# A change to a kernel

A Trainium2 kernel in Tile for eight cores. Each change is traced through the code before it is run; then its result is given, and at the end why.

## The inputs

From the reference program:

~~~python
D_MODEL = 1024
BATCH = 1
SEQ = 1024
DEPTH = 1
GRID_W = 64
CTX_LEN = 256
MLSTM_HEADS = 8
MLSTM_DH = 128
MLSTM_W = MLSTM_HEADS * MLSTM_DH
MLSTM_CHUNK = 64
GLA_HEADS = 4
GLA_DK_HEAD = 128
GLA_DV_HEAD = 256
GLA_DK = GLA_HEADS * GLA_DK_HEAD
GLA_DV = GLA_HEADS * GLA_DV_HEAD
GLA_RANK = 16
GLA_TAU = 16.0
GLA_CHUNK = 16
D_FF = 2816
ALPHA = (2.0 * DEPTH) ** 0.25
BETA = (8.0 * DEPTH) ** -0.25
EPS = 1e-5
SPLITS = (MLSTM_W, MLSTM_W, MLSTM_W, MLSTM_W, 4 * MLSTM_HEADS, GLA_DK, GLA_DK, GLA_DV, GLA_DV, 2 * GLA_RANK, D_MODEL, D_MODEL)
N_IN = sum(SPLITS)
kernel_name = 'hybrid_mlstm_gla_convglu_prefix'
_first_inputs = setup_float32
_narrow_inputs = setup_float32
~~~

The reference program's inputs, by name, type and shape, before any split over the cores:

~~~text
x: bfloat16 [1, 1024, 1024]
c: bfloat16 [1, 1024]
ctx: bfloat16 [1, 256, 1024]
c_ctx: bfloat16 [1024]
w_mod: bfloat16 [1, 1024, 6144]
b_mod: bfloat16 [1, 6144]
w_in: bfloat16 [1, 1024, 9280]
b_in: bfloat16 [1, 9280]
conv_qk: bfloat16 [1, 3, 2048]
gla_gate_w_fwd: bfloat16 [1, 16, 512]
gla_gate_b_fwd: bfloat16 [1, 512]
gla_gate_w_bwd: bfloat16 [1, 16, 512]
gla_gate_b_bwd: bfloat16 [1, 512]
mlstm_norm_g: bfloat16 [1, 1024]
gla_norm_g: bfloat16 [1, 1024]
w_branch_mlstm: bfloat16 [1, 1024, 1024]
w_branch_gla: bfloat16 [1, 1024, 1024]
w_out: bfloat16 [1, 1024, 1024]
ln1_g: bfloat16 [1, 1024]
ln1_b: bfloat16 [1, 1024]
w_up: bfloat16 [1, 1024, 5632]
b_up: bfloat16 [1, 5632]
ffn_conv_w: bfloat16 [1, 3, 3, 2816]
ffn_conv_b: bfloat16 [1, 2816]
w_down: bfloat16 [1, 2816, 1024]
b_down: bfloat16 [1, 1024]
ln2_g: bfloat16 [1, 1024]
ln2_b: bfloat16 [1, 1024]
~~~

## The kernel

This version passes the check below. Parts that the changes do not touch are left out, as marked.

~~~python
import numpy as np
import ml_dtypes
import concourse.bass as bass
from concourse import mybir
from concourse.libnrt import PhysicalAddress, get_dma_mask_from_physical, logical_to_physical_core_id
BF = mybir.dt.bfloat16
F32 = mybir.dt.float32
U8 = mybir.dt.uint8
U16 = mybir.dt.uint16
AF = mybir.ActivationFunctionType
OP = mybir.AluOpType
ALL = [list(range(8))]
ALPHA = 2.0 ** 0.25
EPS = 1e-5
BFNP = ml_dtypes.bfloat16
def input_shard_spec():
    return {}
def _tables():
    eye = np.eye(128, dtype=np.float32)
    rev = eye[::-1].copy()
    s = np.arange(128)[:, None]
    t = np.arange(128)[None, :]
# ... lines 23 to 30 left out
    for L in (4, 8):
        masks.append(((s // (2 * L) == t // (2 * L)) & (s % (2 * L) < L) & (t % (2 * L) >= L)).astype(np.uint16))
    r2 = np.stack([eye, rev]).astype(BFNP)
    ltri = np.zeros((128, 128), np.float32)
# ... lines 35 to 48 left out
def kernel(tc, ins, outs):
# ... lines 50 to 54 left out
    V, S, G, T, D = nc.vector, nc.scalar, nc.gpsimd, nc.tensor, nc.sync
# ... lines 56 to 64 left out
    def lim(v, hi):
        return nc.s_assert_within(v, 0, hi, skip_runtime_bounds_check_because=why)
# ... lines 67 to 76 left out
    NEUTRAL = (AF.Copy, AF.Identity, AF.Square, AF.Abs)
    ep = {"pre": None, "cur": []}
    nosync = mybir.DependencyInfo(mybir.DependencyClass.NoSync, mybir.DependencyReason.DATA)
    def after(a, b):
        tc.add_manual_dep(a.ins, b.ins.name, nosync, reason="order")
    class InOrder:
        engines = []
        def __init__(self, eng):
            self.eng, self.on, self.last = eng, False, None
            InOrder.engines.append(self)
        def __getattr__(self, name):
            f = getattr(self.eng, name)
            if name not in ("matmul", "activation", "tensor_tensor", "tensor_scalar", "scalar_tensor_tensor", "tensor_copy", "reciprocal", "bn_stats", "bn_aggr"):
                return f
            def call(*args, **kw):
                i = f(*args, **kw)
                if self.on:
                    if self.last is not None:
                        after(i, self.last)
                    self.last = i
                return i
            return call
    def in_order(on):
        for e in InOrder.engines:
            e.on, e.last = on, None
    InOrder.engines = []
    V, S, G, T = InOrder(nc.vector), InOrder(nc.scalar), InOrder(nc.gpsimd), InOrder(nc.tensor)
    def epoch(name):
        p = S.preload_act_table_set(name)
        for i in ep["cur"]:
            after(p, i)
        if ep["pre"] is not None:
            after(p, ep["pre"])
        ep["pre"], ep["cur"] = p, []
    def act(out, in_, func, **kw):
        i = S.activation(out=out, in_=in_, func=func, **kw)
        if func not in NEUTRAL:
            after(i, ep["pre"])
            ep["cur"].append(i)
        return i
    from contextlib import ExitStack
    with ExitStack() as es:
        keep = es.enter_context(tc.sbuf_pool(name="keep", bufs=1))
        pp = es.enter_context(tc.psum_pool(name="pp", bufs=1))
        cnt = [0]
        BUFS = {"A": 3, "M": 3, "B": 2}
        stream = ["any"]
        def bank(shape, dt=F32):
            cnt[0] += 1
            t = stream[0] if stream[0] != "any" else "AMBAMBAM"[cnt[0] % 8]
            return pp.tile(shape, dt, tag=t, bufs=BUFS[t], name=f"bank{cnt[0]}")
        def tl(pool, shape, dt, name, **kw):
            return pool.tile(shape, dt, name=name, **kw)
        ph1 = ExitStack()
        p1 = ph1.enter_context(tc.sbuf_pool(name="p1", bufs=1))
        def x2(shape, name, dt=BF):
            return tl(p1, shape, dt, name, tag="xc", bufs=11)
        def w4(shape, name, dt=F32):
            return tl(p1, shape, dt, name, tag="w4", bufs=2)
        def w2(shape, name):
            return tl(p1, shape, BF, name, tag="w2", bufs=6)
        def scr(shape, name):
            return tl(p1, shape, F32, name, tag="scr", bufs=1)
        def chunked(src, n0, n):
            return src[:, n0:n0 + n].rearrange("(k p) n -> p k n", p=128) if isinstance(n0, int) else src[:, bass.ds(n0, n)].rearrange("(k p) n -> p k n", p=128)
# ... lines 142 to 153 left out
        D.dma_start(out=cb[:, 0:2, :].rearrange("p a f -> p (a f)"), in_=cb_d[:, 0:256])
        ident, jrev = cb[:, 0, :], cb[:, 1, :]
        rmat = tl(keep, [128, 128], BF, "rmat")
        D.dma_start(out=rmat[:], in_=r2_d[bass.ds(dr, 1), :, :].rearrange("a p f -> (a p) f"))
        NV = 420
# ... lines 159 to 169 left out
        for c in range(10):
# ... lines 171 to 174 left out
            else:
                blk = D.snap(dr * (7 - 2 * (c - 2)) + (c - 2))
                D.dma_start(out=x_c[:], in_=ins["x"][0, bass.ds(blk * 128, 128), :])
            xc.append(x_c)
        gw = tl(p1, [34, 128], BF, "gw")
        D.dma_start(out=gw[0:16, :], in_=ins["gla_gate_w_fwd"][0, :, bass.ds(hh * 128, 128)])
# ... lines 181 to 195 left out
        wm2 = tl(p1, [128, 8, 4, 128], BF, "wm2", tag="w8")
        for i, g in enumerate((3, 4, 2, 5)):
            D.dma_start(out=wm2[:, :, i, :], in_=chunked(w_mod[0], pid * 128 + 1024 * g, 128))
        scb = x2([128, 8, 128], "scb")
        wo = x2([128, 8, 128], "wo")
        def wfull(src, name):
            r = []
            for hf in range(2):
                w = tl(keep, [128, 8, 512], BF, f"{name}{hf}", tag="wst", bufs=5)
                D.dma_start(out=w[:], in_=src[:, hf * 512:(hf + 1) * 512].rearrange("(k p) n -> p k n", p=128))
                r.append(w)
            return r
        D.dma_start(out=wo[:], in_=chunked(w_in[0], pid * 128 + 3072, 128))
        w_z = wfull(w_in[0, :, 6176:7200], "w_z")
        w_ga = wfull(w_in[0, :, 7232:8256], "w_ga")
        cs = scr([16, 2, 128], "cs")
        act(cs[:, 0, :], crows[:], AF.Tanh, scale=0.5)
        V.scalar_tensor_tensor(out=cs[:, 1, :], in0=cs[:, 0, :], scalar=1.0, in1=crows[:], op0=OP.add, op1=OP.mult)
        csb = tl(keep, [16, 128], BF, "csb")
        V.tensor_scalar(out=csb[:], in0=cs[:, 1, :], scalar1=0.5, scalar2=None, op0=OP.mult)
        ps = bank([128, 2, 8])
        T.matmul(ps[:].rearrange("p a b -> p (a b)"), lhsT=csb[:], rhs=cb[0:16, 0, 0:16], start=True, stop=True)
        sc_t = tl(keep, [128, 2, 8], BF, "sc_t")
        V.tensor_copy(out=sc_t[:], in_=ps[:])
        V.tensor_copy(out=scb[:], in_=sc_t[:, 0, :].rearrange("p (k a) -> p k a", a=1).to_broadcast([128, 8, 128]))
        col = tl(keep, [128, 16], F32, "col")
        ps = bank([128, 6])
        T.matmul(ps[:], lhsT=bmr[:], rhs=cb[0:6, 0, 0:6], start=True, stop=True)
        V.tensor_copy(out=col[:, 0:6], in_=ps[:])
        ps = bank([128, 2, 2])
# ... lines 226 to 229 left out
        V.tensor_scalar(out=mod_my[:, 0, :], in0=ps[:, 0, :], scalar1=col[:, 0:1], scalar2=None, op0=OP.add)
        V.tensor_scalar(out=mod_my[:, 1, :], in0=ps[:, 1, :], scalar1=col[:, 1:2], scalar2=1.0, op0=OP.add, op1=OP.add)
        mod1 = tl(p1, [128, 8, 4], F32, "mod1")
        with tc.collective(replica_groups=ALL, shared_outs=[mod1[:]], sems=1) as cc:
            inc = cc.remote_dma_broadcast_einops(mod1[:], mod_my[:].rearrange("p a b -> p (a b)"), remote_sem=cc.sems[0], repeat="R p f -> S p R f")
            cc.wait_inc(cc.sems[0], inc, acquire=[mod1[:]])
            trig = [i for i in nc.cur_bb.bb.instructions if i.engine == mybir.EngineType.Pool][-1]
        rowf = tl(keep, [12, 384], BF, "rowf")
        V.memset(rowf[:], 0.0)
        with tc.issue_after(trig):
# ... lines 240 to 257 left out
            bm2 = tl(p1, [128, 2, 128], BF, "bm2")
            for i, g in enumerate((2, 5)):
                G.dma_start(out=bm2[:, i, :], in_=ins["b_mod"][0:1, bass.ds(gpid * 128 + 1024 * g, 128)].to_broadcast([128, 128]))
            G.dma_start(out=rowf[0:9, 0:352], in_=ins["ffn_conv_w"][0].rearrange("a b c -> (a b) c")[:, bass.ds(gpid * 352, 352)])
# ... lines 262 to 266 left out
        recv_g = tl(keep, [128, 8, 256], BF, "recv_g")
        recv_m = tl(keep, [128, 8, 128], BF, "recv_m")
        cx = ExitStack()
        cc = cx.enter_context(tc.collective(replica_groups=ALL, shared_outs=[pv[:], pkq[:], gmod[:], recv_g[:], recv_m[:]], sems=4))
        for i, (a, b) in enumerate(((8, 0), (-8, 8), (8, 16), (-8, 24))):
            g = V.snap(vdr * a + vpid + b)
            V.tensor_copy(out=wv[:, :, 384 + i:385 + i], in_=wg32[:, :, bass.ds(g, 1)])
            V.tensor_copy(out=bv[:, 384 + i:385 + i], in_=bg32[:, bass.ds(g, 1)])
        ut = tl(keep, [128, 8, 1280], BF, "ut", tag="ut")
        def transpose8(src, ident_):
            r = []
            for hf in range(2):
                ps = bank([128, 4, 128])
                for i in range(4):
                    k = hf * 4 + i
                    T.matmul(ps[:, i, :], lhsT=src[:, k * 128:(k + 1) * 128], rhs=ident_, start=True, stop=True)
                r.append(ps)
            return r
        AFF = {1: (0, 256, 1), 5: (256, 512, 0), 9: (768, 512, 0)}
        for c in range(10):
            for hf, ps in enumerate(transpose8(xc[c], rmat[:])):
                o = ut[:, hf * 4:hf * 4 + 4, c * 128:(c + 1) * 128]
                if hf == 0:
                    V.tensor_copy(out=o, in_=ps[:])
                else:
                    act(o, ps[:], AF.Copy)
            if c in AFF:
                o, n, w = AFF[c]
                for k in range(8):
                    u = ut[:, k, o:o + n]
                    if k % 3 == 2:
                        act(u, u, AF.Identity, scale=mod1[:, k, 2 + w:3 + w], bias=mod1[:, k, w:w + 1])
                    else:
                        V.tensor_scalar(out=u, in0=u, scalar1=mod1[:, k, 2 + w:3 + w], scalar2=mod1[:, k, w:w + 1], op0=OP.mult, op1=OP.add)
# ... lines 301 to 305 left out
        def v_chunk(c):
            o = 0 if c < 6 else 256
            ps = bank([128, NV])
            for k in range(8):
                T.matmul(ps[:, o:NV], lhsT=ut[:, k, c * 128:(c + 1) * 128], rhs=wv[:, k, o:NV], start=(k == 0), stop=(k == 7))
            V.tensor_tensor(out=graw[:, c, :], in0=ps[:, 384:420], in1=bv[:, 384:420], op=OP.add)
            V.tensor_tensor(out=vm[:, c, 0:128], in0=ps[:, 256:384], in1=bv[:, 256:384], op=OP.add)
            if c < 6:
                V.tensor_tensor(out=vg[:, c, :], in0=ps[:, 0:256], in1=bv[:, 0:256], op=OP.add)
        for c in range(6):
            v_chunk(c)
        ps = bank([128, 10])
        T.matmul(ps[:], lhsT=rowa[:], rhs=cb[0:16, 0, 6:16], start=True, stop=True)
        V.tensor_copy(out=col[:, 6:16], in_=ps[:])
        stream[0] = "B"
        qg = tl(p1, [128, 1024], BF, "qg", tag="qg")
        kg = tl(p1, [128, 1280], BF, "kg")
# ... lines 323 to 328 left out
        for arm in tc.SwitchCoreId([mybir.EngineType.Pool], n=128):
# ... lines 330 to 333 left out
            for dst, src in ((pv[:], vg[:, 2:6, :]), (pkq[:, 0, :], kg[:, 256:768]), (pkq[:, 1, :], qg[:, 0:512])):
                cc.remote_dma(dst, src, remote_sem=cc.sems[3], pid=pa.pnc, routing_id=pa.rid, dma_engine_mask=mask)
            cc.wait_inc(cc.sems[3], 3 * get_dma_mask_from_physical(to, mine).bit_count(), acquire=[pv[:], pkq[:]])
        stream[0] = "any"
        for c in range(6, 10):
            v_chunk(c)
# ... lines 340 to 342 left out
        G.tensor_copy(out=kg[:, 768:1280], in_=pkq[:, 0, ::-1])
        G.tensor_copy(out=qg[:, 512:1024], in_=pkq[:, 1, ::-1])
        stream[0] = "A"
        rt = w2([34, 1280], "rt")
        G.memset(rt[32:34, :], 1.0)
        gws = tl(p1, [34, 128], BF, "gws")
        V.tensor_scalar(out=gws[:], in0=gw[:], scalar1=dmask[:, 0:1], scalar2=None, op0=OP.mult)
        for g0, g1 in ((0, 4), (4, 8), (8, 10)):
            ps = bank([128, (g1 - g0), 128])
            for c in range(g0, g1):
                T.matmul(ps[0:32, c - g0, :], lhsT=rb[:, c, :], rhs=ident, start=True, stop=True)
            V.tensor_copy(out=rt[0:32, g0 * 128:g1 * 128], in_=ps[0:32, :, :].rearrange("p a f -> p (a f)"))
        la = w2([128, 10, 128], "la")
        for g0, g1 in ((0, 4), (4, 8), (8, 10)):
# ... lines 357 to 360 left out
            t1 = scr([128, 512], "lt1")
            act(t1[:, 0:n * 128], ps[:], AF.Softplus, scale=-1.0)
            V.tensor_scalar(out=la[:, g0:g1, :].rearrange("p a f -> p (a f)"), in0=t1[:, 0:n * 128], scalar1=-1.0 / 16.0, scalar2=-21.0, op0=OP.mult, op1=OP.max)
        stream[0] = "M"
        i32, j32, ltri = cf[:, 0, :], cf[:, 1, :], cf[:, 2, :]
        gi = tl(p1, [128, 2, 64], F32, "gi")
# ... lines 367 to 372 left out
        for w in range(2):
            ps = bank([128, 128])
            T.matmul(ps[0:32, :], lhsT=gi[:, w, 0:32], rhs=i32, start=True, stop=True)
            T.matmul(ps[32:64, :], lhsT=gi[:, w, 32:64], rhs=j32, start=True, stop=True)
            gps.append(ps)
        P = 64
        ones = tl(p1, [128, 128], F32, "ones")
        V.memset(ones[:], 1.0)
        lf = tl(p1, [P, 128], F32, "lf")
        act(lf[:], gps[1][0:P, :], AF.Softplus, scale=-1.0)
        epoch("exp_and_others")
        fl = tl(p1, [P, 128], F32, "fl")
        V.tensor_tensor_scan(out=fl[:], data0=ones[0:P, :], data1=lf[:], initial=0.0, op0=OP.mult, op1=OP.subtract)
        al = tl(p1, [P, 128], F32, "al")
        V.tensor_tensor(out=al[:], in0=gps[0][0:P, :], in1=fl[:], op=OP.subtract)
        cm = tl(p1, [P, 128], F32, "cm")
        V.tensor_tensor_scan(out=cm[:], data0=ones[0:P, :], data1=al[:], initial=-1e30, op0=OP.mult, op1=OP.max)
        ps = bank([128, 1])
        T.matmul(ps[0:P, :], lhsT=ltri[0:P, 0:P], rhs=fl[:, 127:128], start=True, stop=True)
        pcol = tl(p1, [P, 4], F32, "pcol")
        V.tensor_copy(out=pcol[:, 0:1], in_=ps[0:P, :])
        V.tensor_tensor(out=pcol[:, 1:2], in0=cm[:, 127:128], in1=pcol[:, 0:1], op=OP.subtract)
        ps = bank([1, 64])
# ... lines 396 to 399 left out
        V.tensor_tensor_scan(out=mr[:, 0, :], data0=mr[:, 3, :], data1=ps[:], initial=-1e30, op0=OP.add, op1=OP.max)
        V.tensor_scalar(out=mr[:, 0, :], in0=mr[:, 0, :], scalar1=0.0, scalar2=None, op0=OP.max)
        V.tensor_copy(out=mr[:, 1, 1:10], in_=mr[:, 0, 0:9])
        V.tensor_copy(out=mr[:, 1, 33:42], in_=mr[:, 0, 32:41])
        V.tensor_tensor(out=mr[:, 2, :], in0=mr[:, 0, :], in1=mr[:, 1, :], op=OP.subtract)
        ps = bank([128, 2])
        T.matmul(ps[0:P, 0:1], lhsT=mr[:, 1, :], rhs=ones[0:1, 0:1], start=True, stop=True)
        T.matmul(ps[0:P, 1:2], lhsT=mr[:, 2, :], rhs=ones[0:1, 0:1], start=True, stop=True)
        V.tensor_copy(out=pcol[:, 2:4], in_=ps[0:P, 0:2])
        bcol = tl(p1, [P, 1], F32, "bcol")
        V.tensor_tensor(out=bcol[:], in0=pcol[:, 0:1], in1=pcol[:, 2:3], op=OP.add)
        ps = bank([128, 64])
        T.matmul(ps[:], lhsT=ones[0:1, :], rhs=mr[:, 2, :], start=True, stop=True)
        decay = tl(p1, [128, 64], F32, "decay")
        act(decay[:], ps[:], AF.Exp, scale=-1.0)
        dd = tl(p1, [P, 128], F32, "dd")
        ap_ = tl(p1, [P, 128], F32, "ap_")
# ... lines 417 to 423 left out
        V.tensor_scalar(out=kw[:], in0=ap_[:], scalar1=pcol[:, 3:4], scalar2=None, op0=OP.subtract)
        ps = bank([128, 3, 64])
        for i, t in enumerate((ap_, kw, mt)):
            T.matmul(ps[:, i, :], lhsT=t[:], rhs=i32[0:P, 0:P], start=True, stop=True)
        kwe = tl(p1, [128, 64], F32, "kwe")
# ... lines 429 to 431 left out
        act(kwe[:], ps[:, 1, :], AF.Exp)
        act(em[:], ps[:, 2, :], AF.Exp, scale=-1.0, bias=lnb[:])
        dhl = tl(p1, [128, 128], BF, "dhl")
        dlo = tl(p1, [P, 128], F32, "dlo")
        V.tensor_copy(out=dhl[0:P, :], in_=dd[:])
        V.tensor_tensor(out=dlo[:], in0=dd[:], in1=dhl[0:P, :], op=OP.subtract)
        V.tensor_copy(out=dhl[64:128, :], in_=dlo[:])
        ahl = tl(p1, [128, 128], BF, "ahl")
        V.tensor_scalar(out=ahl[0:P, :], in0=ap_[:], scalar1=-1.0, scalar2=None, op0=OP.mult)
        V.scalar_tensor_tensor(out=dlo[:], in0=ap_[:], scalar=-1.0, in1=ahl[0:P, :], op0=OP.mult, op1=OP.subtract)
        V.tensor_copy(out=ahl[64:128, :], in_=dlo[:])
        stream[0] = "M"
        colb = tl(keep, [128, 50], F32, "colb")
        ps = bank([128, 50])
        T.matmul(ps[:], lhsT=rowb[:], rhs=cb[0:50, 0, 0:50], start=True, stop=True)
        V.tensor_copy(out=colb[:], in_=ps[:])
        hbias = tl(keep, [128, 34], F32, "hbias")
        V.tensor_scalar(out=hbias[:], in0=colb[:, 0:34], scalar1=0.5, scalar2=None, op0=OP.mult)
        uo = tl(keep, [128, 8, 128], BF, "uo", tag="uo")
        for hf, ps in enumerate(transpose8(xown, ident)):
            for i in range(4):
                k = hf * 4 + i
# ... lines 454 to 456 left out
        ps = bank([128, 258])
# ... lines 458 to 463 left out
        V.tensor_tensor(out=gt[:], in0=ps[:, 0:128], in1=bm2[:, 0, :], op=OP.add)
        V.tensor_scalar(out=gm[:, 0:128], in0=gt[:], scalar1=0.5 / ALPHA, scalar2=None, op0=OP.mult)
        V.tensor_tensor(out=gm[:, 128:256], in0=ps[:, 128:256], in1=bm2[:, 1, :], op=OP.add)
        V.tensor_scalar(out=gmc[:, 0:1], in0=ps[:, 256:257], scalar1=col[:, 3:4], scalar2=None, op0=OP.add)
        V.tensor_scalar(out=gmc[:, 1:2], in0=ps[:, 257:258], scalar1=col[:, 4:5], scalar2=1.0, op0=OP.add, op1=OP.add)
        V.tensor_copy(out=gm[:, 256:258], in_=gmc[:])
        V.tensor_tensor(out=gm[:, 258:260], in0=gmc[:], in1=gm[:, 256:258], op=OP.subtract)
        cinc = [cc.remote_dma_broadcast_einops(gmod[:], gm[:], remote_sem=cc.sems[0], repeat="R p f -> S p R f")]
        stream[0] = "A"
        stage_g = w4([128, 8, 256], "stage_g", BF)
        slots = [V.snap(vdr * (7 - 2 * j) + j) for j in range(8)]
# ... lines 475 to 481 left out
        ps = bank([128, 2, 128])
# ... lines 483 to 486 left out
        V.tensor_tensor(out=ks[:, 0:2, :], in0=kg[:, 0:256].rearrange("p (a f) -> p a f", f=128), in1=ext[:], op=OP.mult)
# ... lines 488 to 490 left out
        def ks_transpose(cs):
            ps = bank([128, 4, 128])
            n = len(cs)
            for i, c in enumerate(cs):
                T.matmul(ps[:, i, :], lhsT=ks[:, c, :], rhs=ident, start=True, stop=True)
            act(kst[:, cs[0]:cs[0] + n, :], ps[:, 0:n, :], AF.Copy)
        def gstate(c):
            ps = bank([128, 256])
            T.matmul(ps[:], lhsT=kst[:, c, :], rhs=vg[:, c, :], start=True, stop=True)
            if c == 0:
                V.tensor_copy(out=sgf[:], in_=ps[:])
            else:
                V.scalar_tensor_tensor(out=sgf[:], in0=sgf[:], scalar=gdec[:, c:c + 1], in1=ps[:], op0=OP.mult, op1=OP.add)
            if c == 0:
                return None
            sb = tl(p1, [128, 256], BF, "sgb", bufs=3)
            G.tensor_copy(out=sb[:], in_=sgf[:])
            return sb
# ... lines 509 to 511 left out
        for grp in range(2):
            ex = tl(p1, [128, 8, 4, 128], BF, "ex", tag="w8")
            exn = tl(p1, [128, 4, 128], BF, "exn")
            for i in range(4):
                c = 2 + grp * 4 + i
                for h in range(2):
# ... lines 518 to 520 left out
                    if h == 1:
                        act(exn[:, i, :], ps[:, 3, :], AF.Exp, scale=-1.0)
            if grp == 1:
                for i in range(2):
                    ps = bank([128, 2, 256])
                    T.matmul(ps[:], lhsT=jrev, rhs=pv[:, 2 - 2 * i:4 - 2 * i, :][:, ::-1, :], start=True, stop=True)
                    act(vg[:, 6 + 2 * i:8 + 2 * i, :], ps[:], AF.Copy)
            q4 = qg[:, grp * 512:(grp + 1) * 512]
            k4 = kg[:, 256 + grp * 512:256 + (grp + 1) * 512]
# ... lines 530 to 535 left out
            V.tensor_tensor(out=kb[:], in0=k4, in1=r4(exn[:]), op=OP.mult)
            a_t = tl(p1, [128, 4, 128], BF, "a_t", bufs=2)
            ps = bank([128, 4, 128])
            for i in range(4):
                T.matmul(ps[:, i, :], lhsT=kb[:, i * 128:(i + 1) * 128], rhs=qb[:, i * 128:(i + 1) * 128], start=True, stop=True)
            V.tensor_tensor(out=a_t[:], in0=ps[:], in1=mb.to_broadcast([128, 4, 128]), op=OP.mult)
            for li, L in enumerate((64, 32, 16, 8, 4)):
                xl = tl(p1, [128, 512], BF, "xl", bufs=2)
                v3 = lambda a: a.rearrange("p (b l) -> p b l", l=2 * L)
                e3 = v3(r4(ex[:, 2 + li, :, :]))
# ... lines 546 to 550 left out
                if L >= 16:
                    for b in range(0, 128, 2 * L):
                        act(a_t[b:b + L, :, b + L:b + 2 * L], ps[b:b + L, :, b + L:b + 2 * L], AF.Copy)
                else:
                    mi = 0 if L == 4 else 1
                    V.copy_predicated(out=a_t[:], mask=mk[:, mi:mi + 1, :].to_broadcast([128, 4, 128]), data=ps[:])
            ks_transpose(list(range(2 + grp * 4, 6 + grp * 4)))
            for i in range(4):
                j = grp * 4 + i
                c = 2 + j
                ps = bank([128, 256])
                T.matmul(ps[:], lhsT=a_t[:, i, :], rhs=vg[:, c, :], start=True, stop=False)
                T.matmul(ps[:], lhsT=qi[:, j, :], rhs=sb[:], start=False, stop=True)
                if j % 2:
                    act(stage_g[:, bass.ds(sslots[j], 1), :].rearrange("p a f -> p (a f)"), ps[:], AF.Copy)
                else:
                    V.tensor_copy(out=stage_g[:, bass.ds(slots[j], 1), :].rearrange("p a f -> p (a f)"), in_=ps[:])
                if c < 9:
                    sb = gstate(c)
        cc.wait_inc(cc.sems[0], cinc[0], acquire=[gmod[:]])
        cinc.append(cc.remote_dma_broadcast_einops(recv_g[:], stage_g[:], remote_sem=cc.sems[1], rearrange="R p S f -> S p R f"))
        stream[0] = "M"
        es_, wbs = [], []
        for d in range(2):
            e = x2([128, 8, 128], f"e{d}")
            wb = x2([128, 1024], f"wb{d}")
            for hf in range(2):
                ps = bank([128, 4, 128])
                pw = bank([128, 4, 128])
                for i in range(4):
                    j = hf * 4 + i
                    c = 2 + j if d == 0 else 41 - j
                    T.matmul(pw[:, i, :], lhsT=hl[:, c:c + 1].to_broadcast([128, 128]), rhs=dhl[:], start=True, stop=True)
                    T.matmul(ps[:, i, :], lhsT=hl[:, c:c + 1].to_broadcast([128, 128]), rhs=dhl[:], start=True, stop=False)
                    T.matmul(ps[:, i, :], lhsT=ahl[:], rhs=hl[:, c:c + 1].to_broadcast([128, 128]), start=False, stop=False)
                    T.matmul(ps[:, i, :], lhsT=ident, rhs=bigm[:, d, :], start=False, stop=True)
                act(e[:, hf * 4:hf * 4 + 4, :], ps[:], AF.Exp, scale=-1.0)
                act(wb[:, hf * 512:hf * 512 + 512], pw[:].rearrange("p a f -> p (a f)"), AF.Exp, scale=-1.0)
            es_.append(e)
            wbs.append(wb)
        stream[0] = "B"
        dgq = tl(p1, [128, 6, 128], BF, "dgq")
        for j in range(2):
            for tap in range(3):
                V.tensor_scalar(out=dgq[:, 3 * j + tap, :], in0=ident, scalar1=col[:, 10 + 2 * tap + j:11 + 2 * tap + j], scalar2=0.5, op0=OP.mult, op1=OP.mult)
        qt = tl(p1, [128, 1024], BF, "qt")
        kt = tl(p1, [128, 1280], BF, "kt")
# ... lines 598 to 609 left out
        for j, nm, o, n in ((1, "c", 0, 256), (1, "l", 256, 1024), (0, "l", 256, 1024)):
            pad = pads[j, nm]
            m = min(512, n)
            for a in range(0, n, 512):
                ps = bank([128, m])
                for tap in range(3):
                    T.matmul(ps[:], lhsT=dgq[:, 3 * j + tap, :], rhs=pad[:, a + tap:a + tap + m], start=(tap == 0), stop=(tap == 2))
                th = tl(p1, [128, 512], BF, "cth", bufs=2)
                act(th[:, 0:m], ps[:], AF.Tanh)
                dst = qt[:, a:a + m] if j == 0 else kt[:, o + a:o + a + m]
                V.scalar_tensor_tensor(out=dst, in0=th[:, 0:m], scalar=1.0, in1=ps[:], op0=OP.add, op1=OP.mult)
        ogt = x2([128, 1024], "ogt")
        for hf in range(2):
            ps = bank([128, 512])
            for k in range(8):
                T.matmul(ps[:], lhsT=wo[:, k, :], rhs=ut[:, k, 256 + hf * 512:768 + hf * 512], start=(k == 0), stop=(k == 7))
            t1 = tl(p1, [128, 512], BF, "oth", tag="oth", bufs=2)
            act(t1[:], ps[:], AF.Tanh, scale=0.5, bias=hbias[:, 0:1])
            V.tensor_scalar(out=ogt[:, hf * 512:hf * 512 + 512], in0=t1[:], scalar1=1.0, scalar2=hbias[:, 1:2], op0=OP.add, op1=OP.mult)
        stream[0] = "M"
        em2 = tl(p1, [128, 8, 2], F32, "em2")
        V.tensor_copy(out=em2[:, :, 0], in_=em[:, 2:10])
        V.tensor_copy(out=em2[:, :, 1], in_=em[:, 34:42][:, ::-1])
        kn = w2([128, 10, 128], "kn")
        khs = [w2([128, 10, 128], f"kh{d}") for d in range(2)]
        for g0, g1 in ((0, 2), (2, 6), (6, 10)):
            ps = bank([128, 4, 128])
            n = g1 - g0
            for c in range(g0, g1):
                T.matmul(ps[:, c - g0, :], lhsT=kt[:, c * 128:(c + 1) * 128], rhs=ident, start=True, stop=True)
            act(kn[:, g0:g1, :], ps[:, 0:n, :], AF.Copy)
            for d in range(2):
                w = kwe[:, g0:g1] if d == 0 else (kwe[:, 32:34] if g0 == 0 else kwe[:, 44 - g1:44 - g0])[:, ::-1]
# ... lines 643 to 648 left out
        def sides():
            for i in range(3):
                wt = (w_z, w_ga, late.get("gb"))[i]
                sd = tl(keep, [128, 8, 128], BF, f"side{i}", tag=f"side{i}")
                for hf in range(2):
                    was, stream[0] = stream[0], "B"
                    ps = bank([128, 4, 128])
                    stream[0] = was
                    for b in range(4):
                        n = hf * 4 + b
                        T.matmul(ps[:, b, :], lhsT=rowb[:], rhs=cb[0:50, 0, 2 + 8 * i + n:3 + 8 * i + n].to_broadcast([50, 128]), start=True, stop=False)
                        for k in range(8):
                            T.matmul(ps[:, b, :], lhsT=wt[hf][:, k, b * 128:(b + 1) * 128], rhs=uo[:, k, :], start=False, stop=(k == 7))
                        if b < 3:
                            yield
                    hs_ = slice(hf * 4, hf * 4 + 4)
                    act(sd[:, hs_, :], ps[:], AF.Tanh, scale=0.5)
                    if i == 0:
                        zb = tl(p1, [128, 4, 128], BF, "zb", bufs=2)
                        V.scalar_tensor_tensor(out=zb[:], in0=sd[:, hs_, :], scalar=1.0, in1=ps[:], op0=OP.add, op1=OP.mult)
                        V.tensor_tensor(out=sd[:, hs_, :], in0=zb[:], in1=ggb[:, hs_].rearrange("p (a f) -> p a f", f=1).to_broadcast([128, 4, 128]), op=OP.mult)
                    if hf == 1:
                        side.append(sd)
                        if i == 0:
                            late["gb"] = wfull(w_in[0, :, 8256:9280], "w_gb")
                        elif i == 1:
                            late["bg"] = wfull(ins["w_branch_gla"][0], "w_bg")
                    elif i == 2:
                        late["bm"] = wfull(ins["w_branch_mlstm"][0], "w_bm")
                    yield
        gen = sides()
        def fill(n):
            for _ in range(n):
                next(gen, None)
        orders = [list(range(10)), [1, 0] + list(range(9, 1, -1))]
        sfs = [tl(p1, [128, 129], F32, f"sf{d}") for d in range(2)]
        for idx in range(9):
            for d in range(2):
                sf, c, ci = sfs[d], orders[d][idx], 32 * d + idx
                ps = bank([128, 129])
                T.matmul(ps[:], lhsT=khs[d][:, c, :], rhs=vm[:, c, 0:129], start=True, stop=True)
                if idx == 0:
                    V.tensor_copy(out=sf[:], in_=ps[:])
                else:
                    V.scalar_tensor_tensor(out=sf[:], in0=sf[:], scalar=decay[:, ci:ci + 1], in1=ps[:], op0=OP.mult, op1=OP.add)
                if idx >= 1:
                    sb = sball[:, d * 8 + idx - 1, :]
                    G.tensor_copy(out=sb[:, 0:129], in_=sf[:])
                    states[d][orders[d][idx + 1]] = sb
            fill(1 if idx < 4 else 2)
        qs_ = []
        for d in range(2):
            q = x2([128, 1024], f"qs{d}")
            for hf in range(2):
                sl = slice(hf * 512, hf * 512 + 512)
                G.tensor_tensor(out=q[:, sl], in0=qt[:, sl], in1=wbs[d][:, sl], op=OP.mult)
            qs_.append(q)
        pts = [x2([128, 8, 128], f"pt{d}") for d in range(2)]
        for hf in range(2):
            ps = bank([128, 4, 128])
            for i in range(4):
                j = hf * 4 + i
                T.matmul(ps[:, i, :], lhsT=kt[:, 256 + j * 128:384 + j * 128], rhs=qt[:, j * 128:(j + 1) * 128], start=True, stop=True)
            for d in range(2):
                V.tensor_tensor(out=pts[d][:, hf * 4:hf * 4 + 4, :], in0=ps[:], in1=es_[d][:, hf * 4:hf * 4 + 4, :], op=OP.mult)
        cc.wait_inc(cc.sems[1], cinc[1], acquire=[recv_g[:]])
        stage_m = tl(p1, [128, 8, 128], BF, "stage_m", tag="qg")
        hs = w4([128, 8, 128], "hs")
        mv = tl(p1, [128, 8, 2], F32, "mv")
        mh = tl(p1, [128, 8], F32, "mh")
        V.memset(mh[:], -0.5)
        mh1 = tl(keep, [128, 4], F32, "mh1")
        V.memset(mh1[:], -0.5)
        rs = tl(p1, [128, 2, 8], F32, "rs")
        xg = x2([128, 1024], "xg")
        xgt = x2([128, 8, 128], "xgt")
        hps, ths = {}, {}
        def main_a(j0):
            stream[0] = "M"
            for j in (j0, j0 + 1):
                c = 2 + j
                stream[0] = "A" if j in (3, 7) else "M"
                ps = hps[j] = bank([128, 2, 256])
                for d in range(2):
                    T.matmul(ps[:, d, 0:129], lhsT=pts[d][:, j, :], rhs=vm[:, c, 0:129], start=True, stop=False)
                    T.matmul(ps[:, d, 0:129], lhsT=qs_[d][:, j * 128:(j + 1) * 128], rhs=states[d][c][:, 0:129], start=False, stop=True)
            rd = ths[j0] = tl(p1, [128, 2, 2], F32, "rd", bufs=3)
            for j in (j0, j0 + 1):
                act(rd[:, j - j0, :], hps[j][:, :, 128], AF.Abs)
            V.tensor_tensor(out=rd[:], in0=rd[:], in1=em2[:, j0:j0 + 2, :], op=OP.max)
            V.reciprocal(out=rd[:], in_=rd[:])
        def main_b(j0):
            rd, sts = ths[j0], []
            for j in (j0, j0 + 1):
                th = tl(p1, [128, 128], F32, "th", bufs=2)
                act(th[:], hps[j][:, 0, 0:128], AF.Copy, scale=rd[:, j - j0, 0:1])
                V.scalar_tensor_tensor(out=hs[:, j, :], in0=hps[j][:, 1, 0:128], scalar=rd[:, j - j0, 1:2], in1=th[:], op0=OP.mult, op1=OP.add)
            for j in (j0, j0 + 1):
                sts.append(tl(p1, [128, 6], F32, "bst", bufs=3))
                V.bn_stats(out=sts[-1][:], in_=hs[:, j, :])
            for j in (j0, j0 + 1):
                V.bn_aggr(out=mv[:, j, :], in_=sts[j - j0][:])
        def rstd(hf):
            r4s = rs[:, 0, hf * 4:hf * 4 + 4]
            V.tensor_scalar(out=r4s, in0=mv[:, hf * 4:hf * 4 + 4, 1], scalar1=EPS, scalar2=None, op0=OP.add)
            G.tensor_tensor(out=r4s, in0=r4s, in1=mh[:, 0:4], op=OP.pow)
        def shift(hf):
            V.scalar_tensor_tensor(out=rs[:, 1, hf * 4:hf * 4 + 4], in0=mv[:, hf * 4:hf * 4 + 4, 0], scalar=-1.0, in1=rs[:, 0, hf * 4:hf * 4 + 4], op0=OP.mult, op1=OP.mult)
        hns = {}
        def norm(j, on_v):
            t1 = hns[j] = tl(p1, [128, 128], BF, "hn", bufs=4)
            if on_v:
                V.tensor_scalar(out=t1[:], in0=hs[:, j, :], scalar1=rs[:, 0, j:j + 1], scalar2=rs[:, 1, j:j + 1], op0=OP.mult, op1=OP.add)
            else:
                act(t1[:], hs[:, j, :], AF.Identity, scale=rs[:, 0, j:j + 1], bias=rs[:, 1, j:j + 1])
        def stage(j):
            stream[0] = "M"
            ps = bank([128, 128])
            T.matmul(ps[:], lhsT=hns[j][:], rhs=ident, start=True, stop=True)
            return V.tensor_tensor(out=stage_m[:, bass.ds(slots[j], 1), :].rearrange("p a f -> p (a f)"), in0=ps[:], in1=ogt[:, j * 128:(j + 1) * 128], op=OP.mult)
        gsum = []
        def gla_sum():
            stream[0] = "A"
            for hf in range(2):
                ps = bank([128, 2, 256])
                T.matmul(ps[:], lhsT=ident, rhs=recv_g[:, 4 * hf:4 * hf + 4:2, :], start=True, stop=False)
                T.matmul(ps[:], lhsT=jrev, rhs=recv_g[:, 4 * hf + 1:4 * hf + 4:2, :], start=False, stop=True)
                gsum.append(ps)
        ss = tl(keep, [128, 4], F32, "ss")
        sq = tl(keep, [128, 256], BF, "sq")
        def gla_square(h):
            act(sq[:], gsum[h // 2][:, h % 2, :], AF.Square, accum_out=ss[:, h:h + 1])
        def gla_rstd():
            V.tensor_scalar(out=ss[:], in0=ss[:], scalar1=1.0 / 256.0, scalar2=EPS, op0=OP.mult, op1=OP.add)
            G.tensor_tensor(out=ss[:], in0=ss[:], in1=mh1[:], op=OP.pow)
        def gla_scale(h):
            o = xg[:, h * 256:(h + 1) * 256]
            if h % 2:
                V.tensor_scalar(out=o, in0=gsum[h // 2][:, h % 2, :], scalar1=ss[:, h:h + 1], scalar2=None, op0=OP.mult)
            else:
                act(o, gsum[h // 2][:, h % 2, :], AF.Copy, scale=ss[:, h:h + 1])
        in_order(True)
        main_a(0)
        main_a(2)
        fill(1)
        main_b(0)
        main_a(4)
        fill(1)
        main_b(2)
        rstd(0)
        main_a(6)
        fill(1)
        main_b(4)
        shift(0)
        gla_sum()
        main_b(6)
        rstd(1)
        norm(0, False)
        norm(1, False)
        last_m = stage(0)
        norm(2, False)
        stage(1)
        norm(3, False)
        stage(2)
        stage(3)
        gla_square(0)
        gla_square(1)
        shift(1)
        fill(1)
        norm(5, True)
        norm(4, False)
        stage(5)
        norm(6, False)
        norm(7, True)
        stage(4)
        stage(7)
        last_m = stage(6)
        cinc.append(cc.remote_dma_broadcast_einops(recv_m[:], stage_m[:], remote_sem=cc.sems[2], rearrange="R p S f -> S p R f"))
        gla_square(2)
        gla_square(3)
        gla_rstd()
        fill(2)
        for h in range(4):
            gla_scale(h)
        fill(1)
        stream[0] = "A"
        for hf, ps in enumerate(transpose8(xg, ident)):
            V.tensor_tensor(out=xgt[:, hf * 4:hf * 4 + 4, :], in0=ps[:], in1=side[0][:, hf * 4:hf * 4 + 4, :], op=OP.mult)
        fill(99)
        gzt, tga, tgb = side
        w_bg, w_bm = late["bg"], late["bm"]
        mixg = x2([128, 8, 128], "mixg")
        mixt = x2([128, 8, 128], "mixt")
        w_o2 = []
        for hf in range(2):
            w = tl(p1, [128, 8, 512], BF, "w_o20", tag="w8") if hf == 0 else tl(keep, [128, 8, 512], BF, "w_o21", tag="wst", bufs=5)
            D.dma_start(out=w[:], in_=ins["w_out"][0, :, hf * 512:hf * 512 + 512].rearrange("(k p) n -> p k n", p=128))
            w_o2.append(w)
        def prescale(hf):
            for k in range(0, 8, 2):
                w4d = w_o2[hf][:, k:k + 2, :].rearrange("p k (a f) -> p k a f", f=128)
                V.tensor_tensor(out=w4d, in0=w4d, in1=gmod[:, hf * 4:hf * 4 + 4, 0:128].rearrange("p (o a) f -> p o a f", o=1).to_broadcast([128, 2, 4, 128]), op=OP.mult)
        def wproj(wt, hf, rhs):
            ps = bank([128, 4, 128])
            for b in range(4):
                for k in range(8):
                    T.matmul(ps[:, b, :], lhsT=wt[hf][:, k, b * 128:(b + 1) * 128], rhs=rhs(k), start=(k == 0), stop=(k == 7))
            return ps
        stream[0] = "A"
        prescale(0)
        for hf in range(2):
            ps = wproj(w_bg, hf, lambda k: xgt[:, k, :])
            hs_ = slice(hf * 4, hf * 4 + 4)
            V.scalar_tensor_tensor(out=mixg[:, hs_, :], in0=tgb[:, hs_, :], scalar=1.0, in1=ps[:], op0=OP.add, op1=OP.mult)
        gmc2 = tl(keep, [128, 8, 2], F32, "gmc2")
        V.tensor_tensor(out=gmc2[:], in0=gmod[:, :, 256:258], in1=gmod[:, :, 258:260], op=OP.add)
        us = tl(keep, [128, 8], F32, "us")
        ub = tl(keep, [128, 8], F32, "ub")
        V.tensor_tensor(out=us[:], in0=colb[:, 34:42], in1=gmc2[:, :, 1], op=OP.mult)
        V.tensor_tensor(out=ub[:], in0=colb[:, 42:50], in1=gmc2[:, :, 1], op=OP.mult)
        V.tensor_tensor(out=ub[:], in0=ub[:], in1=gmc2[:, :, 0], op=OP.add)
        prescale(1)
        cc.wait_inc(cc.sems[2], cinc[2], acquire=[recv_m[:]])
        cx.close()
        for hf in range(2):
            ps = wproj(w_bm, hf, lambda k: recv_m[:, k, ::-1] if k % 2 else recv_m[:, k, :])
            hs_ = slice(hf * 4, hf * 4 + 4)
            t1 = tl(p1, [128, 4, 128], BF, "mth", tag="oth", bufs=2)
            V.scalar_tensor_tensor(out=t1[:], in0=tga[:, hs_, :], scalar=1.0, in1=ps[:], op0=OP.add, op1=OP.mult)
            V.tensor_tensor(out=mixt[:, hs_, :], in0=t1[:], in1=mixg[:, hs_, :], op=OP.add)
        stream[0] = "any"
        UP = ((0, 32), (32, 32), (64, 64))
        u2a = tl(keep, [128, 2, 8, 256], BF, "u2a", tag="wst", bufs=5)
        u2b = tl(keep, [128, 8, 512], BF, "u2b", tag="wst", bufs=5)
        u2 = [u2a[:, 0, :, :], u2a[:, 1, :, :], u2b[:]]
        cx = ExitStack()
        cu = cx.enter_context(tc.collective(replica_groups=ALL, shared_outs=u2, sems=3))
        incs = []
        lst1 = tl(keep, [128, 2, 6], F32, "lst1")
        mv1 = tl(keep, [128, 4], F32, "mv1")
        pso = [bank([128, 512]) for hf in range(2)]
        for hf in range(2):
            T.matmul(pso[hf][:], lhsT=ident, rhs=xown[:, hf * 512:hf * 512 + 512], start=True, stop=False)
        for k0 in range(0, 8, 4):
            for hf in range(2):
                for k in range(k0, k0 + 4):
                    T.matmul(pso[hf][:], lhsT=mixt[:, k, :], rhs=w_o2[hf][:, k, :], start=False, stop=(k == 7))
        for hf in range(2):
            V.bn_stats(out=lst1[:, hf, :], in_=pso[hf][:])
        V.bn_aggr(out=mv1[:, 0:2], in_=lst1[:].rearrange("p a f -> p (a f)"))
        V.tensor_scalar(out=mv1[:, 2:3], in0=mv1[:, 1:2], scalar1=EPS / ALPHA ** 2, scalar2=None, op0=OP.add)
        G.tensor_tensor(out=mv1[:, 3:4], in0=mv1[:, 2:3], in1=mh1[:, 0:1], op=OP.pow)
        V.scalar_tensor_tensor(out=mv1[:, 2:3], in0=mv1[:, 0:1], scalar=-1.0, in1=mv1[:, 3:4], op0=OP.mult, op1=OP.mult)
        xh1 = tl(keep, [128, 1024], BF, "xh1", tag="uo")
        act(xh1[:, 0:512], pso[0][:], AF.Identity, scale=mv1[:, 3:4], bias=mv1[:, 2:3])
        V.tensor_scalar(out=xh1[:, 512:1024], in0=pso[1][:], scalar1=mv1[:, 3:4], scalar2=mv1[:, 2:3], op0=OP.mult, op1=OP.add)
        u2mt = tl(keep, [128, 2, 8, 64], BF, "u2mt", tag="side0")
        u2f = u2mt[:].rearrange("p i k t -> p (i k t)")
        u2m = [u2f[:, 8 * o:8 * o + 8 * n].rearrange("p (k t) -> p k t", k=8) for o, n in UP]
        xps = transpose8(xh1, ident)
        for i, (t0, n) in enumerate(UP):
            for k in range(8):
                o = u2m[i][:, k, :]
                src = xps[k // 4][:, k % 4, t0:t0 + n]
                if k >= 4:
                    ep["cur"].append(act(o, src, AF.Identity, scale=us[:, k:k + 1], bias=ub[:, k:k + 1]))
                else:
                    last_u = V.tensor_scalar(out=o, in0=src, scalar1=us[:, k:k + 1], scalar2=ub[:, k:k + 1], op0=OP.mult, op1=OP.add)
            incs.append(cu.remote_dma_broadcast_einops(u2[i], u2m[i].rearrange("p k t -> p (k t)"), remote_sem=cu.sems[i], repeat="R p f -> S p R f"))
        in_order(False)
        for _ in range(11):
            ps = bank([128, 512])
            T.matmul(ps[:], lhsT=ident, rhs=xh1[:, 512:1024], start=True, stop=True)
        for i in range(3):
            cu.wait_inc(cu.sems[i], incs[i], acquire=[u2[i]])
        cx.close()
        epoch("gelu_apprx_tanh_and_others")
# ... lines 926 to 931 left out
        D.dma_start(out=wdn[0:96, 2, :], in_=ins["w_down"][0, bass.ds(pid * 352 + 256, 96), :])
        lnr = tl(keep, [128, 4, 1024], BF, "lnr", tag="wst", bufs=5)
        for i, n in enumerate(("ln1_g", "ln1_b", "ln2_g", "ln2_b")):
            D.dma_start(out=lnr[:, i, :], in_=ins[n][0:1, :].to_broadcast([128, 1024]))
        MT = (128, 128, 96)
        colf = tl(keep, [128, 3, 12], F32, "colf")
        ps = bank([128, 3, 12])
        for m in range(3):
            T.matmul(ps[:, m, :], lhsT=rowf[:, m * 128:(m + 1) * 128], rhs=cb[0:12, 0, 0:12], start=True, stop=True)
        V.tensor_copy(out=colf[:], in_=ps[:])
# ... lines 942 to 947 left out
        ph1.close()
        p2 = es.enter_context(tc.sbuf_pool(name="p2", bufs=1, reuse_waits="tile"))
        bdn = tl(p2, [128, 1024], BF, "bdn")
        G.dma_start(out=bdn[:], in_=ins["b_down"][0:1, :].to_broadcast([128, 1024]))
# ... lines 952 to 955 left out
        for i in [i for i in range(27) if i < 9 or i in (12, 13, 14, 15, 16, 17)]:
            G.tensor_scalar(out=dg[:, i, :], in0=ident, scalar1=colf[:, i // 9, i % 9:i % 9 + 1], scalar2=None, op0=OP.mult)
        rcv = [tl(p2, [128, 8, n], BF, f"rcv{i}") for i, n in enumerate((512, 256, 256))]
        every = [tl(p2, [128, 8, 512], BF, f"every{q}") for q in range(2)]
        for q in range(2):
            G.memset(every[q][:], 0.0)
        cx = ExitStack()
        ct = cx.enter_context(tc.collective(replica_groups=ALL, shared_outs=[t[:] for t in rcv + every], sems=5))
        incs = []
        val = [tl(p2, [128, 16, 64], BF, f"val{m}") for m in range(3)]
        EARLY = ((3, 4, 5), (0, 1, 2, 6, 7, 8))
        LATE = (((), ()), ((0, 1, 2), ()), ((0, 1, 2, 6, 7, 8), (3, 4, 5)))
        accb = [tl(p2, [128, 2, 8, 64], BF, f"accb{m}") for m in range(3)]
        def tapview(m, par, tap):
            dy, dx = tap // 3, tap % 3
            return gpad[m][0:MT[m], par + dy:min(par + dy + 16, 18):2, dx:dx + 64]
        def up(ps, i, gv, m):
            t0, n = UP[i]
            t0 = 0 if i == 2 else t0
            for k in range(8):
                T.matmul(ps[0:MT[m], :, t0:t0 + n], lhsT=wup[:, k, gv, m * 128:m * 128 + MT[m]],
                         rhs=u2[i][:, :, k * n:(k + 1) * n], start=(k == 0), stop=(k == 7))
        accs = {}
        def conv_dve(m, par, taps, first, last):
# ... lines 980 to 982 left out
            acc = accs[m, par][0:n, :, :]
            for j, tap in enumerate(taps):
                g_ = tapview(m, par, tap)
                w_ = colf[0:n, m, tap:tap + 1]
# ... lines 987 to 991 left out
        for i, gv, m in [(i, gv, m) for i in range(2) for gv in range(2) for m in range(3)]:
# ... lines 993 to 1011 left out
            if gv == 0:
                for par in range(2):
                    taps = (EARLY if i == 0 else LATE[m])[par]
                    if taps and i == 1 and m == 2 and par == 1:
                        acc = accs[m, par][0:n, :, :]
                        for tap in taps:
                            t1 = tl(p2, [128, 8, 64], F32, "ptap", bufs=2)
                            w_ = colf[0:n, m, tap:tap + 1].rearrange("p (a f) -> p a f", a=1).to_broadcast([n, 8, 64])
                            G.tensor_tensor(out=t1[0:n, :, :], in0=tapview(m, par, tap), in1=w_, op=OP.mult)
# ... lines 1021 to 1025 left out
        for m in range(3):
            n = MT[m]
            for par in range(2):
                rest = [t for t in range(9) if t not in EARLY[par] + LATE[m][par]]
                ge = tl(p2, [128, 8, 64], BF, "ge", bufs=3)
                src = accb[m][0:n, par, :, :]
                if rest:
                    ps = bank([128, 8, 64])
                    for j, tap in enumerate(rest):
                        T.matmul(ps[0:n, :, :], lhsT=dg[0:n, 9 * m + tap, 0:n], rhs=tapview(m, par, tap), start=(j == 0), stop=False)
                    T.matmul(ps[0:n, :, :], lhsT=ident[0:n, 0:n], rhs=src, start=False, stop=True)
                    src = ps[0:n, :, :]
                act(ge[0:n, :, :], src, AF.Gelu_apprx_tanh, bias=colf[0:n, m, 9:10])
# ... lines 1039 to 1041 left out
        for hf in range(2):
# ... lines 1043 to 1045 left out
        V.tensor_tensor(out=t1[:], in0=t1[:], in1=lnr[:, 1, :], op=OP.add)
        i = V.tensor_tensor(out=hb[:].rearrange("p (a f) -> p a f", f=128), in0=g2v, in1=bdn[:].rearrange("p (a f) -> p a f", f=128), op=OP.mult)
        after(i, last_u)
        V.scalar_tensor_tensor(out=hb[:], in0=t1[:], scalar=ALPHA, in1=hb[:], op0=OP.mult, op1=OP.add)
        st = tl(p2, [128, 3, 6], F32, "lst")
        h2 = tl(p2, [128, 1024], F32, "h2")
        PC = ((0, 512), (512, 256), (768, 256))
        part = [tl(p2, [128, 8, n], BF, f"part{i}") for i, (o, n) in enumerate(PC)]
        for pi, (o, w) in enumerate(PC):
            for r in range(8):
                ps = bank([128, w])
# ... lines 1057 to 1061 left out
                else:
                    act(part[pi][:, r, :], ps[:], AF.Copy)
            incs.append(ct.remote_dma_broadcast_einops(rcv[pi][:], part[pi][:], remote_sem=ct.sems[pi], rearrange="R p S f -> S p R f"))
        for pi, (o, w) in enumerate(PC):
            ct.wait_inc(ct.sems[pi], incs[pi], acquire=[rcv[pi][:]])
            ps = bank([128, w])
            for r in range(8):
                T.matmul(ps[:], lhsT=ident, rhs=rcv[pi][:, r, :], start=(r == 0), stop=(r == 7))
            V.tensor_tensor(out=h2[:, o:o + w], in0=ps[:], in1=hb[:, o:o + w], op=OP.add)
            V.bn_stats(out=st[:, pi, :], in_=h2[:, o:o + w])
        mvl = tl(p2, [128, 4], F32, "mvl")
        V.bn_aggr(out=mvl[:, 0:2], in_=st[:].rearrange("p a f -> p (a f)"))
        V.tensor_scalar(out=mvl[:, 2:3], in0=mvl[:, 1:2], scalar1=EPS, scalar2=None, op0=OP.add)
        G.tensor_tensor(out=mvl[:, 3:4], in0=mvl[:, 2:3], in1=mh1[:, 0:1], op=OP.pow)
        V.scalar_tensor_tensor(out=mvl[:, 2:3], in0=mvl[:, 0:1], scalar=-1.0, in1=mvl[:, 3:4], op0=OP.mult, op1=OP.mult)
        xh2 = tl(p2, [128, 1024], BF, "xh2")
        res = tl(p2, [128, 1024], BF, "res")
        for q in range(2):
            sl = slice(q * 512, (q + 1) * 512)
            act(xh2[:, sl], h2[:, sl], AF.Identity, scale=mvl[:, 3:4], bias=mvl[:, 2:3])
            V.tensor_tensor(out=xh2[:, sl], in0=xh2[:, sl], in1=lnr[:, 2, sl], op=OP.mult)
            V.tensor_tensor(out=res[:, sl], in0=xh2[:, sl], in1=lnr[:, 3, sl], op=OP.add)
        for arm in tc.SwitchCoreId([mybir.EngineType.Pool], n=128):
# ... lines 1085 to 1089 left out
            for q in range(2):
                ct.remote_dma(every[q][:, rank, :], res[:, q * 512:(q + 1) * 512], remote_sem=ct.sems[3 + q], pid=pa.pnc, routing_id=pa.rid, dma_engine_mask=mask)
            if rank == 0:
                total = sum(get_dma_mask_from_physical(p, to[0]).bit_count() for p in to)
                for q in range(2):
                    ct.wait_inc(ct.sems[3 + q], total, acquire=[every[q][:]])
        for q in range(2):
            D.dma_start(out=out[0, :, q * 512:(q + 1) * 512].rearrange("(r p) f -> p r f", p=128), in_=every[q][:])
        cx.close()
~~~

## The check

Each version is built for the chip and then run in the instruction-level simulator with its race detector on. The run must end, and the outputs must be finite and agree with the reference within bounds. A version can fail by a data race, a semaphore race, a deadlock, NaN or inf, wrong values, a read of memory that it has not written, or a refusal by the build. The simulator fills memory that was never written with NaN and refuses most reads of bytes that still belong to an earlier tile. Tile gives a tile its slot at its first write; tiles of one tag take their slots in the order in which the code first writes them, while other ready work may be reordered; a deadlock over slots is found when the kernel is built.

## Change 1, to the kernel above

~~~diff
--- before.py
+++ after.py
@@ -710,7 +710,7 @@
                 j = hf * 4 + i
                 T.matmul(ps[:, i, :], lhsT=kt[:, 256 + j * 128:384 + j * 128], rhs=qt[:, j * 128:(j + 1) * 128], start=True, stop=True)
             for d in range(2):
-                V.tensor_tensor(out=pts[d][:, hf * 4:hf * 4 + 4, :], in0=ps[:], in1=es_[d][:, hf * 4:hf * 4 + 4, :], op=OP.mult)
+                (G if hf else V).tensor_tensor(out=pts[d][:, hf * 4:hf * 4 + 4, :], in0=ps[:], in1=es_[d][:, hf * 4:hf * 4 + 4, :], op=OP.mult)
         cc.wait_inc(cc.sems[1], cinc[1], acquire=[recv_g[:]])
         stage_m = tl(p1, [128, 8, 128], BF, "stage_m", tag="qg")
         hs = w4([128, 8, 128], "hs")
@@ -735,14 +735,18 @@
             rd = ths[j0] = tl(p1, [128, 2, 2], F32, "rd", bufs=3)
             for j in (j0, j0 + 1):
                 act(rd[:, j - j0, :], hps[j][:, :, 128], AF.Abs)
+        def main_r(j0):
+            rd = ths[j0]
             V.tensor_tensor(out=rd[:], in0=rd[:], in1=em2[:, j0:j0 + 2, :], op=OP.max)
             V.reciprocal(out=rd[:], in_=rd[:])
+            for j in (j0, j0 + 1):
+                th = ths[j, 0] = tl(p1, [128, 128], F32, "th", bufs=2)
+                act(th[:], hps[j][:, 0, 0:128], AF.Copy, scale=rd[:, j - j0, 0:1])
         def main_b(j0):
-            rd, sts = ths[j0], []
             for j in (j0, j0 + 1):
-                th = tl(p1, [128, 128], F32, "th", bufs=2)
-                act(th[:], hps[j][:, 0, 0:128], AF.Copy, scale=rd[:, j - j0, 0:1])
-                V.scalar_tensor_tensor(out=hs[:, j, :], in0=hps[j][:, 1, 0:128], scalar=rd[:, j - j0, 1:2], in1=th[:], op0=OP.mult, op1=OP.add)
+                V.scalar_tensor_tensor(out=hs[:, j, :], in0=hps[j][:, 1, 0:128], scalar=ths[j0][:, j - j0, 1:2], in1=ths[j, 0][:], op0=OP.mult, op1=OP.add)
+        def main_c(j0):
+            sts = []
             for j in (j0, j0 + 1):
                 sts.append(tl(p1, [128, 6], F32, "bst", bufs=3))
                 V.bn_stats(out=sts[-1][:], in_=hs[:, j, :])
@@ -790,49 +794,50 @@
         in_order(True)
         main_a(0)
         main_a(2)
+        main_r(0)
+        main_b(0)
+        main_r(2)
         fill(1)
-        main_b(0)
         main_a(4)
-        fill(1)
+        main_c(0)
         main_b(2)
-        rstd(0)
-        main_a(6)
-        fill(1)
-        main_b(4)
-        shift(0)
+        main_r(4)
         gla_sum()
-        main_b(6)
-        rstd(1)
-        norm(0, False)
-        norm(1, False)
-        last_m = stage(0)
-        norm(2, False)
-        stage(1)
-        norm(3, False)
-        stage(2)
-        stage(3)
         gla_square(0)
         gla_square(1)
-        shift(1)
         fill(1)
-        norm(5, True)
-        norm(4, False)
-        stage(5)
-        norm(6, False)
-        norm(7, True)
-        stage(4)
-        stage(7)
-        last_m = stage(6)
-        cinc.append(cc.remote_dma_broadcast_einops(recv_m[:], stage_m[:], remote_sem=cc.sems[2], rearrange="R p S f -> S p R f"))
+        main_a(6)
+        main_c(2)
+        rstd(0)
+        main_b(4)
+        main_r(6)
         gla_square(2)
         gla_square(3)
+        main_c(4)
+        shift(0)
+        main_b(6)
         gla_rstd()
+        main_c(6)
+        rstd(1)
+        fill(2)
+        for j in range(4):
+            norm(j, False)
+            stage(j)
         fill(2)
         for h in range(4):
             gla_scale(h)
+        stream[0] = "A"
+        xps = transpose8(xg, ident)
+        shift(1)
+        norm(5, True)
+        norm(4, False)
+        norm(7, True)
+        norm(6, False)
         fill(1)
-        stream[0] = "A"
-        for hf, ps in enumerate(transpose8(xg, ident)):
+        for j in (5, 4, 7, 6):
+            last_m = stage(j)
+        cinc.append(cc.remote_dma_broadcast_einops(recv_m[:], stage_m[:], remote_sem=cc.sems[2], rearrange="R p S f -> S p R f"))
+        for hf, ps in enumerate(xps):
             V.tensor_tensor(out=xgt[:, hf * 4:hf * 4 + 4, :], in0=ps[:], in1=side[0][:, hf * 4:hf * 4 + 4, :], op=OP.mult)
         fill(99)
         gzt, tga, tgb = side
~~~

### Trace

1. The diff, hunk by hunk.
 - Hunk 1: for `hf == 1` the product into `pts[d]` moves from `V` to `G`. It touches `ps` (a bank), `es_[d]` and `pts[d]` (tag "xc").
 - Hunk 2: `main_a` is cut after the `Abs` reads. A new `main_r` holds max, reciprocal and the `th` copies (tag "th", bufs 2). `main_b` keeps the combine, and `main_c` takes `bn_stats`/`bn_aggr` (tag "bst", bufs 3).
 - Hunk 3: the sequence is reordered. `gla_sum` and its squares come earlier, `transpose8(xg, ident)` goes before the last four stages, and `recv_m`'s broadcast follows it. It touches tags "M", "A", "hn", "rd" and `cc.sems[2]`.

2. Hunk 1, the operand memory. The loop is `for hf in range(2): ps = bank([128, 4, 128])`. `bank` returns `pp.tile(...)`, and `pp` is `es.enter_context(tc.psum_pool(name="pp", bufs=1))`, so `ps` is PSUM: 4*128*4 = 2048 bytes, one whole bank. `T.matmul(ps[:, i, :], ...)` fills it, which only PSUM permits.
 - Trip `hf = 0`: `(G if hf else V)` is `V`. One PSUM input and one SBUF input are legal there.
 - Trip `hf = 1`, d = 0: the engine is `G`, with `in0=ps[:]`.

3. Is `G` truly the GpSimd engine here? `V, S, G, T, D = nc.vector, nc.scalar, nc.gpsimd, nc.tensor, nc.sync`, later wrapped as `InOrder(nc.gpsimd)`. The wrapper's `call` runs `f(*args, **kw)` with `f = getattr(self.eng, name)`. It adds only an ordering edge, and only when `self.on`, so it reroutes nothing. The call is fixed to GpSimd, and no engine choice is left to a scheduler.

4. Is a PSUM operand legal on that engine? The Trainium skill's PSUM page says that GpSimd can neither read nor write PSUM, and that a GpSimd op with a PSUM operand fails the back end's verifier. The other `G` operations printed here take SBUF, among them `q` from `qt` and `wbs`, `sb` from `sgf`, `rs` from `mh`, `ss` from `mh1`, `dg` from `ident` and `colf`. Even `G.tensor_tensor(... in0=tapview(...))` reads `gpad`, whose allocation is left out; nothing rests on it. The new line is different in kind: both trips over `d` at `hf = 1` hand `G` a bank. This is unconditional and met on every build.

5. Hunk 2, names. `ths[j0]` has integer keys and `ths[j, 0]` has tuple keys, so no entry overwrites another. `main_r(0)` writes `ths[0, 0]` and `ths[1, 0]` before `main_b(0)` reads them. `main_b` no longer has a local `rd`, and reads `ths[j0][:, j - j0, 1:2]` instead. `main_c` defines its own `sts`.

6. Slots of "th" and "rd": can the new split jam? Tag "th" has 2 slots. `main_r(0)` takes both, `main_b(0)` reads both, and then `main_r(2)` takes them again. The order is r0, b0, r2, b2, r4, b4, r6, b6, so never are more than two live. "rd" has 3 slots: the fourth, in `main_a(6)`, reuses that of j0 = 0, whose last reader is `main_b(0)`, earlier in the order. "bst" holds two per `main_c`, with 3 slots; the third and fourth allocations wait on `bn_aggr` of the preceding pair, already issued.

7. Banks of tag "M" (3 slots): j = 0, 1, 2 fill them. `main_a(4)` needs those of 0 and 1, whose last readers are `main_r(0)` (the `th` copies) and `main_b(0)`, both written before it. `main_a(6)` takes for j = 6 the slot of j = 2, read last by `main_b(2)`, also before. The first `stage(0)` takes j = 4's slot, freed by `main_b(4)`. No cycle arises.

8. Banks of tag "A" (3 slots): j = 3, then `gsum[0]`, `gsum[1]`, then j = 7. Four tiles want three slots; j = 7 takes j = 3's, which `main_b(2)` has read before `main_a(6)`. The two transpose banks then need slots of `gsum`, last read by `gla_scale(0..3)`, which stand before `xps = transpose8(xg, ident)`. `xps` stays live across four "M" stages and one "B" fill, none of which asks for "A". That suspicion of a slot deadlock fails on these counts.

9. Moved reads.
 - `rstd(0)` reads `mv[:, 0:4, 1]`, written by `main_c(0)` and `main_c(2)`, both earlier.
 - `shift(0)` follows `rstd(0)`; `rstd(1)` follows `main_c(4)` and `main_c(6)`; `shift(1)` follows that.
 - `gla_rstd` reads all four columns of `ss`, and the four squares precede it.
 - `gla_sum` reads `recv_g`, and `cc.wait_inc(cc.sems[1], cinc[1], ...)` still stands before the whole sequence.

10. "hn" has 4 slots: norms 0 to 3 are each followed by their stage. Then norms 5, 4, 7, 6 take four slots and the stages run 5, 4, 7, 6. Each `hns[j]` is written before `stage(j)`. All eight columns of `stage_m` are written before the `recv_m` broadcast, by stages 0 to 3 and then 5, 4, 7, 6, so the message is complete and `cinc[2]` is still its index.

11. `side[0]` is read after the broadcast. The state loop gives 4*1 + 5*2 = 14 fills. A side yields four times per half, thus eight in all, so the first side is appended well before. This place is in order.

12. Weighing. The reordering holds on slots, banks and data at every place checked. Hunk 1 alone breaks a hardware rule: two GpSimd instructions take a PSUM tile as `in0`, regardless of schedule. That is met while building, ahead of any simulated race or value. The forecast is a refusal by the build.

Verdict before the run: the build refuses it (chance of passing: 2 in 100).

### Result

The version was refused by the build.

~~~text
ValueError: I-2064 (InstTensorTensor): ins[0], tensor 'bank153_2059', is in PSUM, which the Pool engine (nc.gpsimd) cannot read or write, and the compiler refuses it. Issue this instruction on nc.vector or nc.scalar, or give it a tensor in SBUF
~~~

## Trying a fix

Step 4, resting on step 2, found this fault: 'bank153_2059' in the message is the `hf == 1` tile `ps`, and ins[0] is `in0=ps[:]`. The repair can issue that product on an engine that reads PSUM; `V` needs no staging tile. No other printed `G` line reads a bank.

~~~diff
--- before.py
+++ after.py
@@ -711,5 +711,5 @@
                 T.matmul(ps[:, i, :], lhsT=kt[:, 256 + j * 128:384 + j * 128], rhs=qt[:, j * 128:(j + 1) * 128], start=True, stop=True)
             for d in range(2):
-                (G if hf else V).tensor_tensor(out=pts[d][:, hf * 4:hf * 4 + 4, :], in0=ps[:], in1=es_[d][:, hf * 4:hf * 4 + 4, :], op=OP.mult)
+                V.tensor_tensor(out=pts[d][:, hf * 4:hf * 4 + 4, :], in0=ps[:], in1=es_[d][:, hf * 4:hf * 4 + 4, :], op=OP.mult)
         cc.wait_inc(cc.sems[1], cinc[1], acquire=[recv_g[:]])
         stage_m = tl(p1, [128, 8, 128], BF, "stage_m", tag="qg")
~~~

With `V` for both halves no Pool instruction takes a bank, and each product has one PSUM and one SBUF input. No tile or slot is added. The split and reordered sequence stays and has not yet been built; its slots of "M", "A", "th", "rd" and "hn" are each freed by earlier lines, the fills still sum to 7, and `last_m` still ends at stage 6. A hidden fault there is possible but unlikely. Chance of passing: 89 in 100.

The patched version passed the check.

The run confirms that the build accepts the product on `V`, and that the split and reordering pass as one; no hunk was run alone, and nothing ran on a chip. The patch cures the fault and adds no ordering edge. It gives up hunk 1, the move of two products off VectorE. The first try's "No other printed `G` line reads a bank" left `gpad`'s allocation unseen; the passing build bears it out.

## Why change 1 failed

The rule that decides is that GpSimd can neither read nor write PSUM; the message states it, and step 4 takes it from the Trainium skill's PSUM page. Before the change the same product ran on `V` for both halves. VectorE may read one tensor input from PSUM, and the other input, `es_[d]`, lies in SBUF, so those lines were legal.

On a chip. The build refuses this version, so no program exists and nothing reaches a chip.

The trace in hindsight. The forecast was right, and steps 2 to 4 decided it.

Step 6 is false on one point about tag "bst": with 3 slots the third tile takes the slot that is still free, and only the fourth waits, for the `bn_aggr` that reads the first tile. That reader is written earlier, so the step's conclusion holds and the forecast does not change.

Step 8 is false where it says that the two transpose banks need the slots of `gsum`. The third slot of "A" is that of j = 7, last read by `main_b(6)`, which is also written before them, so only one of the two must take a slot of `gsum`. Its conclusion holds too.

Recounted: 4 + 10 = 14 fills and eight yields per side are right. The patched version keeps the new sequence of `main_r`, `main_b`, `main_c` and stages, so its pass bears out the conclusions of steps 5 to 11 for that check. Step 4 left `gpad`'s allocation open, and nothing rested on it.

To carry over. When a change moves an instruction to GpSimd, trace each tensor operand to the pool it came from; one taken from a PSUM pool makes the build refuse the kernel.
